# A change to a kernel

A Trainium2 kernel in raw Bass. Each change is traced through the code before it is run; then its result is given, and at the end why.

## The inputs

From the reference program:

~~~python
D_MODEL = 1024
BATCH = 1
SEQ = 512
DEPTH = 1
DEC_BATCH = 8
DEC_SEQ = 8
PAST_LEN = 2048
PAGE_SIZE = 128
A_GROUPS = ((128, 1), (512, 4), (2048, 16))
A_N_GROUPS = 3
A_HEADS = 8
A_HEAD_DIM = 64
A_WIDTH = A_HEADS * A_HEAD_DIM
A_STEPS = 128
A_BLOCK = 128
B_CHUNK = 128
B_GROUPS = 8
B_WIDTH = D_MODEL
B_GROUP_DIM = B_WIDTH // B_GROUPS
MOE_GROUPS = 4
MOE_EXPERTS_PER_GROUP = 4
MOE_EXPERTS = MOE_GROUPS * MOE_EXPERTS_PER_GROUP
MOE_TOP_K = 2
MOE_HIDDEN = 512
EPS = 1e-6
IN_COLS = 3 * A_N_GROUPS * A_WIDTH + 2 * B_WIDTH + 2 * D_MODEL
kernel_name = 'hybrid_dilated_attn_sgu_hmoe_step'
_drawn_inputs = setup_inputs
def setup_inputs(seed: int = 0) -> dict:
    key = jax.random.key(seed)
    ks = iter(jax.random.split(key, 40))
    def nrm(shape, scale):
        return jax.random.normal(next(ks), shape, jnp.float32) * scale
    L, D = DEPTH, D_MODEL
    x_prompt = nrm((BATCH, SEQ, D), 1.0)
    x_sample = nrm((DEC_BATCH, DEC_SEQ, D), 1.0)
    cache_kv_w128 = nrm((L, DEC_BATCH, min(A_GROUPS[0][0], PAST_LEN), 2, A_HEADS, A_HEAD_DIM), 1.0)
    cache_kv_w512 = nrm((L, DEC_BATCH, min(A_GROUPS[1][0], PAST_LEN), 2, A_HEADS, A_HEAD_DIM), 1.0)
    cache_kv_w2048 = nrm((L, DEC_BATCH, min(A_GROUPS[2][0], PAST_LEN), 2, A_HEADS, A_HEAD_DIM), 1.0)
    c_prompt = nrm((BATCH, D), 1.0)
    c_sample = nrm((DEC_BATCH, D), 1.0)
    return {
        'x_prompt': x_prompt,
        'x_sample': x_sample,
        'cache_kv_w128': cache_kv_w128,
        'cache_kv_w512': cache_kv_w512,
        'cache_kv_w2048': cache_kv_w2048,
        'c_prompt': c_prompt,
        'c_sample': c_sample,
        'w_ada': nrm((L, D, 6 * D), 0.5 * D ** -0.5),
        'b_ada': nrm((L, 6 * D), 0.02),
        'norm1_g': 1.0 + nrm((L, D), 0.05),
        'norm2_g': 1.0 + nrm((L, D), 0.05),
        'w_in': nrm((L, D, IN_COLS), D ** -0.5),
        'sgu_ln_g': 1.0 + nrm((L, B_WIDTH), 0.05),
        'sgu_ln_b': nrm((L, B_WIDTH), 0.02),
        'sgu_w': jnp.tril(nrm((L, B_GROUPS, B_CHUNK, B_CHUNK), B_CHUNK ** -0.5)),
        'sgu_b': 1.0 + nrm((L, B_GROUPS, B_CHUNK), 0.1),
        'w_pa': nrm((L, A_WIDTH, D), A_WIDTH ** -0.5),
        'w_pb': nrm((L, B_WIDTH, D), B_WIDTH ** -0.5),
        'w_o': nrm((L, D, D), D ** -0.5),
        'w_route_group': nrm((L, D, MOE_GROUPS), D ** -0.5),
        'b_route_group': nrm((L, MOE_GROUPS), 0.01),
        'w_route_expert': nrm((L, MOE_GROUPS, D, MOE_EXPERTS_PER_GROUP), D ** -0.5),
        'b_route_expert': nrm((L, MOE_GROUPS, MOE_EXPERTS_PER_GROUP), 0.01),
        'w_gate': nrm((L, MOE_EXPERTS, D, MOE_HIDDEN), D ** -0.5),
        'w_up': nrm((L, MOE_EXPERTS, D, MOE_HIDDEN), D ** -0.5),
        'w_down': nrm((L, MOE_EXPERTS, MOE_HIDDEN, D), MOE_HIDDEN ** -0.5),
        'normf_g': 1.0 + nrm((D,), 0.05),
        'w_ada_final': nrm((D, 2 * D), 0.5 * D ** -0.5),
        'b_ada_final': nrm((2 * D,), 0.02),
    }
def setup_inputs(seed=0):
    import zlib
    import numpy as np
    out = dict(_drawn_inputs(seed))
    spreads = {}
    factors = {'cache_kv_w128': 5.943,
     'cache_kv_w512': 2.905,
     'norm2_g': 3.394,
     'sgu_ln_b': 2.753,
     'sgu_b': 4.274,
     'b_route_group': 8.0,
     'b_route_expert': 8.0,
     'cache_kv_w2048': 4.329}
    for name, (base, spread) in spreads.items():
        noise = np.random.default_rng([zlib.crc32(name.encode()), seed]).standard_normal(out[name].shape)
        drawn = base * np.exp(spread * noise) if base else spread * noise
        out[name] = __import__('jax').numpy.asarray(drawn.astype(out[name].dtype))
    for name, factor in factors.items():
        out[name] = (out[name] * factor).astype(out[name].dtype)
    return out
~~~

## The kernel

This version passes the check below. Parts that the changes do not touch are left out, as marked.

~~~python
from contextlib import ExitStack
import numpy as np
import concourse.bass as bass
from concourse import mybir
F32 = mybir.dt.float32
F32R = mybir.dt.float32r
U32 = mybir.dt.uint32
ALU = mybir.AluOpType
ACT = mybir.ActivationFunctionType
AX = mybir.AxisListType
P = 128
D = 1024
KD = D // P
SEQ, NB, NT = 512, 8, 8
NS = NB * NT
TILES = 5
ROWS = [P] * 4 + [NS]
TOK = SEQ + NS
H, DH = 8, 64
# ... lines 20 to 23 left out
CH = 512
E_ALL, FF = 16, 512
CAP = 128
EROWS = 640
EPS = 1e-6
NEG = -1e30
SLOTS = 4
SLOT = 4096
HALF = SLOT // 2
# ... lines 33 to 42 left out
    at = 0
# ... lines 44 to 50 left out
def slopes():
    n = 24
    return np.exp2(-8.0 * np.arange(1, n + 1, dtype=np.float32) / np.float32(n)).reshape(3, 8).astype(np.float32)
def constants():
    c = np.zeros((P, CONST_W), np.float32)
    def put(name, rows, a):
        c[:rows, CST[name][0]:CST[name][1]] = a
    i = np.arange(P)
    put("ident", P, np.eye(P))
# ... lines 60 to 62 left out
    r = np.arange(NS)
    put("dmask", NS, (r % H)[:, None] == np.arange(AW)[None, :] // DH)
    put("seltok", NS, (r // H)[:, None] == np.arange(NT)[None, :])
    sel = np.zeros((4, 32, P + NS))
    sel[:, 0, :P] = 1
    sel[:, 1 + r // NT, P + r] = 1
    put("selmod", P, sel.reshape(P, P + NS))
    put("rep", NT, np.arange(NT)[:, None] == (r % NT)[None, :])
    put("blkt", NS, (r // NT)[:, None] == (r // NT)[None, :])
    put("iota", P, np.arange(16)[None, :])
    put("ebase", P, np.arange(16)[None, :] * EROWS)
    put("valid", P, (i[:, None] + P * np.arange(TILES)[None, :]) < TOK)
# ... lines 75 to 81 stand in the diff
    return a.reshape(P, 4 * TILES).astype(np.uint32)
def prompt_bias():
    s = slopes()
    q, k = np.arange(P)[:, None], np.arange(P)[None, :]
    out = np.full((4, P, H, P), NEG, np.float32)
    for kind, g, dist, ok in ((0, 0, q + P - k, k >= q), (1, 0, q - k, k <= q), (2, 1, 4 * (q - k), k <= q),
                              (3, 2, 4 * (q - k), (k <= q) & ((q - k) % 4 == 0))):
        dist = dist.astype(np.float32)
        for hp in range(H):
            out[kind, :, hp][ok] = -(s[g, head_of(hp)] * dist)[ok]
    return out
def sample_bias():
    s = slopes()
    out = np.full((NB, NS, 3, KEYS), NEG, np.float32)
    for g, dil in enumerate(DILS):
        for t in range(NT):
            for h in range(H):
                row = t * H + h
                c = np.arange(STEPS)
                j = (t + WINS[g] - (c * dil + t % dil)) // dil
                ok = (j >= 0) & (j <= STEPS)
                out[:, row, g, :STEPS][:, ok] = -(s[g, h] * (dil * j).astype(np.float32))[ok]
                for n in range(t + 1):
                    if (t - n) % dil == 0:
                        for b in range(NB):
                            out[b, row, g, STEPS + b * NT + n] = -(s[g, h] * np.float32(t - n))
    return out
def copy_keys(tp, KT, kt_read):
    def copy(eng, unit, b, x):
# ... lines 111 to 114 left out
        src = tp.bank(u).rearrange("p (k n) -> p k n", k=4)
        if tp.users[u] == "act":
            unit.activation(KT[:, n % 3, :, :], src, ACT.Copy).then_inc(tp.done(u), 1)
        else:
            unit.tensor_copy(KT[:, n % 3, :, :], src).then_inc(tp.done(u), 1)
    return copy
class Ring:
    def __init__(self, banks, filled, emptied_act, emptied_dve):
        self.banks, self.filled = banks, filled
# ... lines 124 to 136 left out
    def wait_filled(self, eng, m):
        eng.wait_ge(self.filled, m + 1)
    def done(self, m):
        return self.emptied[self.users[m]]
def build(nc, t, out):
    ctx = ExitStack()
    with ctx:
        def sem(name):
            return ctx.enter_context(nc.semaphore(name))
        def dram(name, shape, dt=F32):
            return nc.dram_tensor(name, shape, dt, kind="Internal").ap()
        ring_w = SLOTS * SLOT
        HT0 = ring_w
        MIX0 = HT0 + 2 * KD * TOK
        WK0 = MIX0 + TILES * D
# ... lines 152 to 154 left out
        arena = ctx.enter_context(nc.sbuf_tensor("arena", [P, STAT0 + 672], F32))
        cst = ctx.enter_context(nc.sbuf_tensor("cst", [P, CONST_W], F32))
        kept, stat = arena[:, KEPT0:STAT0], arena[:, STAT0:STAT0 + 672]
        psum = ctx.enter_context(nc.psum_tensor("psum", [P, 8, CH], F32))
# ... lines 159 to 169 left out
        def at(start, *shape):
            return shaped(arena[:, start:start + int(np.prod(shape))], shape)
        laid = {}
        def part(start, *shape):
            n = int(np.prod(shape))
            if (start, n) not in laid:
                laid[start, n] = nc.alloc_sbuf_tensor_at(f"part_{start}_{n}", [P, n], F32R, offset=base + 4 * start)
# ... lines 177 to 179 left out
        def slot(n):
            return at((n % SLOTS) * SLOT, SLOT)
        def half_slot(n):
            first = (n % SLOTS) * SLOT
            return at(first, 4, CH), *parts(first + HALF, first, 4, CH)
        hT, hT_lo = parts(HT0, HT0 + KD * TOK, KD, TOK)
        mix = at(MIX0, TILES, D)
# ... lines 187 to 190 left out
        mod = at(WK0, 3, 2, D)
        gain1 = at(WK0 + 4096, D)
        lng, lnb = at(WK0 + 5120, D), at(WK0 + 6144, D)
        x0 = at(WK0 + 7168, TILES, D)
        obT, obT_lo = parts(WK0, KEPT0, KD, TOK)
# ... lines 196 to 198 left out
        crow = at(MIX0, D)
        modrow = at(MIX0 + 1024, CH)
        modbias = at(MIX0 + 2048, CH)
        junk1 = at(MIX0 + 3072, D)
# ... lines 203 to 221 left out
        gain = at(WK0 + 6144, D)
        sga = at(WK0 + 7168, TILES, D)
# ... lines 224 to 226 left out
        hrow = at(MIX0, TILES, D)
        junk = at(KEPT0 + 6 * CH, D)
        h2T = at(HT0, KD, TOK)
# ... lines 230 to 238 left out
        slot_u = stat[:, 580:584].bitcast(U32).rearrange("p (b n) -> p b n", b=2)
        dest_u = stat[:, 584:588].bitcast(U32).rearrange("p (b n) -> p b n", b=2)
        RT0 = KEPT0 + 6 * CH + D
# ... lines 242 to 246 left out
        sc5, id5, e1m, e2m = (rt(260 + 5 * n, TILES) for n in range(4))
        pick, m1, m2, mask, place = (rt(280 + 80 * n, TILES, 16) for n in range(5))
        rowf = rt(680, 2, TILES)
        tmp5 = rt(690, TILES, 4, 4)
        MOE_SLOTS = 6
        TAIL0 = MOE_SLOTS * SLOT
        xg = at(TAIL0, 2, D)
        yb = at(TAIL0 + 2 * D, 2, D)
        acT, acT_lo = parts(TAIL0 + 4 * D, TAIL0 + 4 * D + CH, 4, P)
        sg, ac = at(TAIL0 + 5 * D, CH), at(TAIL0 + 5 * D + CH, CH)
        xgT, xgT_lo = parts(KEPT0, KEPT0 + 2 * D, 2, KD, P)
# ... lines 258 to 265 stand in the diff
        mv = stat[:, 240:250].rearrange("p (i n) -> p i n", i=TILES)
        nmin = stat[:, 176:208].rearrange("p (i h) -> p i h", i=4)
        fw, fd = (stat[:, a:a + 96].rearrange("p (i g h) -> p i g h", i=4, g=3) for a in (312, 408))
        KV_OUTS = [4, 4 + 10, 4 + 10 + 10]
        const_in, x_in, c_in = sem("const_in"), sem("x_in"), sem("c_in")
        slot_in = [sem(f"slot_in{i}") for i in range(SLOTS)]
        mm_filled, mm_act, mm_dve = sem("mm_filled"), sem("mm_act"), sem("mm_dve")
        tp_filled, tp_act, tp_dve = sem("tp_filled"), sem("tp_act"), sem("tp_dve")
        act_step, dve_step, pool_step = sem("act_step"), sem("dve_step"), sem("pool_step")
        silu_done = sem("silu_done")
        hi_done, lo_done = sem("hi_done"), sem("lo_done")
        turned_hi = sem("turned_hi")
        row_out, mod_in = sem("row_out"), sem("mod_in")
        ada_read, ada_out = sem("ada_read"), sem("ada_out")
        rowbias_in = [sem(f"rowbias_in{n}") for n in range(2)]
        q_zero, gain_used = sem("q_zero"), sem("gain_used")
        bias_zero, mix_out, mix_back = sem("bias_zero"), sem("mix_out"), sem("mix_back")
        bias_in, rowbias_zero = sem("bias_in"), sem("rowbias_zero")
        o_out = [sem(f"o_out{i}") for i in range(2)]
        stat_set = sem("stat_set")
        gain_in, sq_done, var_done, sqrt_done, hn_done = (sem(n) for n in (
            "gain_in", "sq_done", "var_done", "sqrt_done", "hn_done"))
        sgu_in, ln_in, lnvar, lnsqrt, vn_done, vout = (sem(n) for n in (
            "sgu_in", "ln_in", "lnvar", "lnsqrt", "vn_done", "vout"))
        sb_in = [sem(f"sb_in{i}") for i in range(2)]
        q_spread, kt_read, s_max, s_exp, p_ready = (sem(n) for n in (
            "q_spread", "kt_read", "s_max", "s_exp", "p_ready"))
        def pair(name):
            return [sem(f"{name}{n}") for n in range(2)]
        half_in = [sem(f"half_in{n}") for n in range(MOE_SLOTS)]
# ... lines 296 to 303 stand in the diff
        pool_turn, all_loaded = sem("pool_turn"), sem("all_loaded")
        x1_in, x1_done, h2_done, rt_in, rt_exp_in, rt_exp, mask_done, rows_done, zero_out, tok_out = (
            sem(n) for n in ("x1_in", "x1_done", "h2_done", "rt_in", "rt_exp_in", "rt_exp", "mask_done", "rows_done",
                             "zero_out", "tok_out"))
        hn_scaled, vn_scaled, h2_scaled, y_scaled = (sem(n) for n in ("hn_scaled", "vn_scaled", "h2_scaled", "y_scaled"))
        y1_scaled = sem("y1_scaled")
        sq2, var2, sqrt2 = sem("sq2"), sem("var2"), sem("sqrt2")
        h2_out = sem("h2_out")
        kv_out, abias_in, scored, exped, oin_in, lse_dif, lse_exp, oc_done = (
            sem(n) for n in ("kv_out", "abias_in", "scored", "exped",
                             "oin_in", "lse_dif", "lse_exp", "oc_done"))
        mm = Ring([psum[:, b, :] for b in range(5)], mm_filled, mm_act, mm_dve)
        ada_bank = psum[:, 5, :]
        tp = Ring([psum[:, b, :] for b in (6, 7)], tp_filled, tp_act, tp_dve)
# ... lines 318 to 370 left out
        modp, mods = dram("modp", (2, 3 * D)), dram("mods", (2, NS, 3 * D))
        mixd = dram("mixd", (TOK, D))
        h2d = dram("h2d", (TOK, D))
        yd = dram("yd", (2 * TOK + CAP, D))
        slots_d = dram("slots_d", (E_ALL * EROWS + CAP, 2), U32)
# ... lines 376 to 386 left out
        def put(name, last, *srcs):
            S0.setdefault(name, []).extend(range(len(stream), len(stream) + len(srcs)))
            stream.extend(srcs)
            slot_last.extend(last)
            split.extend([False] * len(srcs))
        def put_chunks(name, last, w, js, between=None):
            for j, pair_ in zip(js, last):
# ... lines 394 to 400 left out
        def tile_by_tile(name):
            last = projected(name, 2)
            return [(last[0][1],) * 2, last[1]]
        def put_ada(G, count):
            w, _, col = ada[G]
            for _ in range(count):
# ... lines 407 to 414 left out
        for g in range(3):
            for j, x in enumerate("qkw"):
# ... lines 417 to 422 left out
        def kv_slots(b, kv, last):
            put(f"{'KV'[kv]}{b}", last, [(slice(0, 1), keys_of(b, kv, 0)), (slice(1, 5), keys_of(b, kv, 1))],
# ... lines 425 to 436 left out
        N_SLOTS = len(stream)
        slot_total, totals = [], [0] * SLOTS
        for n, src in enumerate(stream):
            totals[n % SLOTS] += 16 * (len(src) if isinstance(src, list) else 1)
            slot_total.append(totals[n % SLOTS])
        halves_to = [sum(split[:n + 1]) for n in range(N_SLOTS)]
# ... lines 443 to 448 left out
        PAIRS = E_ALL // 2
        def rounds_of(eng):
            tp.wait_emptied(eng, tp.first["pos"])
            return eng.value_load(rounds_u[0:1, 0:1], min_val=1, max_val=EROWS // CAP)
        def prime(eng, *sems):
            for s in sems:
                eng.sem_inc(s, 1)
        block = ctx.enter_context(nc.Block())
        def wait_slot_read(eng, n):
            last = slot_last[n]
            if isinstance(last, tuple):
                eng.wait_ge(ada_read, last[1] + 1)
            else:
                eng.wait_ge(mm_filled, last + 1)
        def store_rows(eng, G):
            eng.wait_ge(ada_out, G + 1)
            for j in range(4):
                r, at_ = 4 * (G - 1) + j, 32 * j
                cols = slice((r % 6) * CH, (r % 6 + 1) * CH)
                eng.dma_start(modp[r // 6:r // 6 + 1, cols], row_a[at_:at_ + 1, :]).then_inc(row_out, 16)
                eng.dma_start(mods[r // 6].rearrange("(b t) n -> b t n", t=NT)[:, :, cols],
                              row_a[at_ + 1:at_ + 9, :].unsqueeze(1).to_broadcast([NB, NT, CH])).then_inc(row_out, 16)
        @block.sync
        def _(sp):
            for n, src in enumerate(stream):
                if n >= SLOTS:
                    wait_slot_read(sp, n - SLOTS)
                if split[n]:
                    sp.dma_start(half_slot(n)[0], src).then_inc(slot_in[n % SLOTS], 16)
                else:
                    for part_, a in src if isinstance(src, list) else [(slice(0, src.shape[1]), src)]:
                        dst = slot(n).rearrange("p (k n) -> p k n", n=a.shape[-1])[:, part_, :]
                        sp.dma_start(dst, a).then_inc(slot_in[n % SLOTS], 16)
                for G in range(1, 4):
                    if n == S0[f"ada{G}"][-1] + SLOTS + 1:
                        store_rows(sp, G)
            def load(w, e, at_, h):
                src = w[bass.ds(e, 1)] if at_ < 4 else w[bass.ds(e, 1), :, h * CH:(h + 1) * CH]
# ... lines 487 to 512 stand in the diff
            pool.dma_start(crow[0:1, :], t["c_prompt"]).then_inc(c_in, 16)
            pool.dma_start(crow[1:1 + NB, :], t["c_sample"]).then_inc(c_in, 16)
            pool.dma_start(cst[:, :], t["consts"]).then_inc(const_in, 16)
            pool.dma_start(x0[:, 0:4, :], t["x_prompt"][0].rearrange("(i p) d -> p i d", p=P)).then_inc(x_in, 16)
            pool.dma_start(x0[0:NS, 4, :], t["x_sample"].rearrange("b t d -> (b t) d")).then_inc(x_in, 16)
            pool.dma_start(gain1, t["norm1_g"].partition_broadcast(P)).then_inc(gain_in, 16)
            def load_biases(dst, G, signal):
                _, b, col = ada[G]
                for j in range(4):
                    c0 = col * ADA_COLS + j * CH
                    pool.dma_start(dst[32 * j:32 * j + 9, :], b[c0:c0 + CH].rearrange("(a n) -> a n", a=1
                                                                                     ).partition_broadcast(9)
# ... lines 525 to 532 left out
            def load_modulation(norm):
                pool.wait_ge(row_out, 32 * (8, 12)[norm])
                for v, which in enumerate((2, 0, 1)):
                    cols = slice(v * D, (v + 1) * D)
# ... lines 537 to 548 left out
            def add_shift(i, x, shift, scaled, done):
                n = ROWS[i]
                pool.wait_ge(scaled, i + 1)
                nc.gpsimd.tensor_tensor(x[0:n, :], x[0:n, :], shift[0:n, :], ALU.add).then_inc(done, 1)
# ... lines 553 to 562 left out
            for g in range(3):
# ... lines 564 to 577 left out
                for part, src in ((0, kn), (1, vn)):
                    for i in range(4):
# ... lines 580 to 582 left out
                        pool.dma_start(rows[:, part * AW:(part + 1) * AW], src[:, i, :]).then_inc(kv_out, 16)
# ... lines 584 to 608 left out
            pool.dma_start(mix[0:NS, 4, :], mixd[SEQ:TOK]).then_inc(mix_back, 16)
# ... lines 610 to 620 left out
            for k in range(2):
                for i in range(TILES):
                    n = ROWS[i]
                    pool.indirect_dma_start(slots_d, bass.IndirectOffsetOnAxis(ap=row_u[0:n, k, i:i + 1], axis=0),
                                            tok_u[0:n, k, i, :], None).then_inc(tok_out, 16)
            pool.wait_ge(tok_out, 16 * 2 * TILES)
            pool.wait_ge(h2_out, 16 * TILES)
            rounds = rounds_of(pool)
            def waited():
                pool.sem_inc(pool_turn, 1)
            def fetch(it, par, turned):
                row = ((it % PAIRS) * 2 + par) * EROWS + (it // PAIRS) * CAP
                pool.dma_start(slot_u[:, par, :], slots_d[bass.ds(row, CAP), :]).then_inc(idx_in[par], 16)
                pool.wait_ge(idx_in[par], it * 16 + 16)
                if turned is not None:
# ... lines 636 to 652 stand in the diff
            fetch(0, 1, None)
            load_modulation(1)
            with pool.Fori(0, rounds * PAIRS) as it:
                for par in range(2):
                    pool.wait_ge(xg_in[par], it * 16 + 16)
                    fetch(it + 1, par, it * 4 + 2 * par + 2)
                    scatter(it, par)
            for par in range(2):
                pool.wait_ge(xg_in[par], rounds * (PAIRS * 16) + 16)
                pool.wait_ge(y_out[par], rounds * (PAIRS * 16) + 16)
            waited()
            def load_outputs(i):
                n = ROWS[i]
                pool.dma_start(yg[0:n, i, :, :], yd[2 * i * P:2 * (i * P + n), :].rearrange("(p k) n -> p k n", k=2)
# ... lines 667 to 680 left out
        def _(pe):
            used = [0]
            def slot_wait(n):
                pe.wait_ge(slot_in[n % SLOTS], slot_total[n])
            def transposes(first, u, n, pieces):
                tp.wait_empty(pe, first + u)
                bank = tp.bank(first + u)
                for k, a in enumerate(pieces):
# ... lines 689 to 694 left out
            def three_passes(out_, hi, lo, w_hi, w_lo, start, stop):
                nc.tensor.matmul(out_, hi, w_hi, start=start, stop=False)
                nc.tensor.matmul(out_, hi, w_lo, start=False, stop=False)
                last_product[0] = nc.tensor.matmul(out_, lo, w_hi, start=False, stop=stop)
            def tally(signal):
                last_product[0].then_inc(signal, 1)
# ... lines 701 to 716 left out
            def half_product(name, lhs, j, g, half, i):
                n = S0[name][2 * j + half]
                half_wait(n)
                _, w_hi, w_lo = half_slot(n)
# ... lines 721 to 723 left out
                for k in range(4):
                    hi, lo = ((x[:, 4 * half + k, SEQ:TOK] if i == 4 else perm(x[:, 4 * half + k, :], g, i))
                              for x in lhs)
                    three_passes(mm.bank(m)[0:ROWS[i], :], hi, lo, w_hi[:, k, :], w_lo[:, k, :],
                                 half == 0 and k == 0, half == 1 and k == 3)
                if half == 1:
                    tally(mm_filled)
            def turn_and_project(turned, src, name, lhs, ready):
                for i in range(TILES + 1):
                    if i < TILES:
                        ready(i)
                        for half in range(2):
                            transposes(tp.first[turned], 2 * i + half, ROWS[i],
                                       [src[0:ROWS[i], i, (4 * half + k) * P:(4 * half + k + 1) * P] for k in range(4)])
# ... lines 738 to 796 left out
            def tile_scores(g, i, keys):
                for kk, kt in enumerate(keys):
# ... lines 799 to 807 left out
            def tile_values(g, i, keys):
# ... lines 809 to 818 left out
                for hp in range(H):
# ... lines 820 to 822 left out
                    for kk, kt in enumerate(keys):
# ... lines 824 to 827 left out
            for g in range(3):
# ... lines 829 to 831 left out
                for j, src in enumerate((qn, kn)):
                    mm.wait_emptied(pe, mm.first[f"{'qk'[j]}{g}"] + TILES - 1)
                    for i in range(TILES):
                        transposes(tp.first[f"qk{g}"], TILES * j + i, ROWS[i],
                                   [src[0:ROWS[i], i, k * P:(k + 1) * P] for k in range(4)])
# ... lines 837 to 962 left out
            for i in range(TILES + 1):
                for e in range(min(i, TILES - 1) + 1 if i < TILES else TILES):
                    own_tile = e == i
                    last = e == min(i, TILES - 1)
                    ins = nc.tensor.matmul(tp.bank(m)[:, 16 * i:16 * i + 16], c_("before") if own_tile else c_("ones"),
                                           mask[:, e, :], start=(e == 0), stop=last)
            ins.then_inc(tp_filled, 1)
            rounds = rounds_of(pe)
            X, GATE, UP, AT, Y = (psum[:, 0, :], psum[:, 1, :]), psum[:, 2, :], psum[:, 3, :], psum[:, 4, :], (
                psum[:, 5, :], psum[:, 6, :])
            ident = c_("ident")
            mm.wait_emptied(pe, len(mm.users) - 1)
            tp.wait_emptied(pe, len(tp.users) - 1)
            def turn_tokens(par, n, it, c):
                if c == 0:
                    pe.wait_ge(xg_in[par], it * 16 + 16)
                if n is not None:
                    pe.wait_ge(x_lo, n * 2 + c - 1)
                for k in range(4):
# ... lines 982 to 1000 stand in the diff
                    ins = nc.tensor.transpose(AT[:, k * P:(k + 1) * P], ac[:, k * P:(k + 1) * P], ident)
                ins.then_inc(at_filled, 1)
            def down(n, split_to):
# ... lines 1004 to 1026 stand in the diff
            def own(ins):
                steps[0] += 1
                ins.then_inc(act_step, 1)
                act.wait_ge(act_step, steps[0])
            def empty(ring, m, dst, n, func, scale=1.0, cols=CH, src=None):
                ring.wait_filled(act, m)
                nc.scalar.activation(dst, ring.bank(m)[0:n, 0:cols] if src is None else src, func,
                                     scale=scale).then_inc(ring.done(m), 1)
            parted = [0]
            def split_to(last):
                for n in range(parted[0], min(last + 1, N_SLOTS)):
                    if split[n]:
                        raw, hi, _ = half_slot(n)
                        act.wait_ge(slot_in[n % SLOTS], slot_total[n])
                        nc.scalar.activation(hi, raw, ACT.Copy).then_inc(hi_done, 1)
                    parted[0] = n + 1
            def turn_hi(first, u, n, dst):
                tp.wait_filled(act, first + u)
                nc.scalar.activation(dst, tp.bank(first + u)[:, 0:4 * n].rearrange("p (k n) -> p k n", k=4),
                                     ACT.Copy).then_inc(turned_hi, 1)
            def turn_in(first, u, n, dst):
                m = first + u
                empty(tp, m, dst, P, ACT.Copy, src=tp.bank(m)[:, 0:4 * n].rearrange("p (k n) -> p k n", k=4))
# ... lines 1050 to 1062 left out
            for s in range(2):
                w = (P, NS)[s]
                for j in range(2):
                    m = mm.first[f"shift{s}"] + j
                    empty(mm, m, mod[0:w, 0, s, j * CH:(j + 1) * CH], w, ACT.Copy)
            split_to(S0["v"][3])
# ... lines 1069 to 1072 left out
            for j in range(2):
                split_to(S0["v"][3] + 2 * j)
# ... lines 1075 to 1077 left out
            split_to(S0["u"][3])
            act.wait_ge(lnvar, 1)
            nc.scalar.activation(lnr, lnr, ACT.Sqrt).then_inc(lnsqrt, 1)
            for j in range(2):
                split_to(S0["u"][3] + 2 * j)
# ... lines 1083 to 1086 left out
            for j in range(2):
                split_to(S0["gb"][3] + 2 * j)
# ... lines 1089 to 1096 left out
            split_to(S0["q0"][1])
            def copy_q(g):
                for i in range(TILES):
                    n = ROWS[i]
                    if i == 2:
                        split_to(S0[f"k{g}"][0])
                    empty(mm, mm.first[f"q{g}"] + i, qn[0:n, i, :], n, ACT.Copy, scale=DH ** -0.5)
# ... lines 1104 to 1117 left out
            for g in range(3):
                split_to(S0[f"k{g}"][1])
                split_to(S0[f"w{g}"][1])
                if g:
                    act.wait_ge(kv_out, 16 * KV_OUTS[g - 1])
                for i in range(TILES):
# ... lines 1124 to 1126 left out
                    ins = nc.scalar.activation(vn[:, i, :] if i < 4 else vs[0:NS, g, :], mm.bank(m)[0:n, :], ACT.Copy)
                    ins.then_inc(mm.done(m), 1)
                for j, (dst, keep) in enumerate(((qT, qTs), (kT, kTs))):
# ... lines 1130 to 1134 left out
                for i in range(1, 4):
                    turned(*tiles[i - 1])
                    if i == 2 and g < 2:
                        split_to(S0[f"q{g + 1}"][1])
# ... lines 1139 to 1146 left out
            for b in range(NB + 2):
                if b == NB:
                    split_to(S0["ga0"][1])
# ... lines 1150 to 1153 left out
                if b >= 2:
                    u = tp.first[f"ot{b - 2}"]
                    tp.wait_filled(act, u)
                    nc.scalar.activation(oT[:, :, SEQ + (b - 2) * NT:SEQ + (b - 1) * NT],
                                         tp.bank(u)[:, 0:4 * NT].rearrange("p (j n) -> p j n", j=4),
                                         ACT.Copy).then_inc(tp_act, 1)
# ... lines 1160 to 1169 left out
                if b == NB:
                    split_to(S0["ga1"][1])
# ... lines 1172 to 1175 left out
            split_to(S0["pa"][0])
            sigmoid_a(1)
            split_to(S0["wo"][2])
# ... lines 1179 to 1182 left out
            split_to(S0["wo"][3])
# ... lines 1184 to 1202 left out
            rounds = rounds_of(act)
            def high(at_, loads):
                raw, hi, _ = expert_half(at_)
                act.wait_ge(half_in[at_], loads)
                nc.scalar.activation(hi, raw, ACT.Copy).then_inc(e_hi, 1)
            def tokens_high(par, n, c):
                act.wait_ge(x_filled, n * 2 + c + 1 if n is not None else c + 1)
                nc.scalar.activation(xgT[:, par, 4 * c:4 * c + 4, :],
                                     psum[:, c, :].rearrange("p (k n) -> p k n", k=4), ACT.Copy).then_inc(x_hi, 1)
            def hidden_high(n):
                act.wait_ge(at_filled, n + 1)
                nc.scalar.activation(acT, psum[:, 4, :].rearrange("p (k n) -> p k n", k=4), ACT.Copy).then_inc(at_hi, 1)
            def silu(n):
# ... lines 1216 to 1241 stand in the diff
                    n = ROWS[i]
                    act.wait_ge(yg_in[i % 2], 16 * (i // 2 + 1))
                    nc.scalar.activation(yg[0:n, i, 0, :], yg[0:n, i, 0, :], ACT.Copy,
                                         scale=w1[0:n, i:i + 1]).then_inc(y1_scaled, 1)
                if i:
                    n = ROWS[i - 1]
                    act.wait_ge(x2_done, i)
                    if i > 1:
                        act.wait_ge(sq3, i - 1)
                    nc.scalar.activation(junk_end[0:n, :], x1[0:n, i - 1, :], ACT.Square,
                                         accum_out=ss[0:n, i - 1:i]).then_inc(sq3, 1)
# ... lines 1253 to 1255 left out
        def _(dve):
# ... lines 1257 to 1263 left out
            def split_to(last):
                for n in range(parted[0], min(last + 1, N_SLOTS)):
# ... lines 1266 to 1287 left out
            V.tensor_scalar(rs, ss, 1.0 / D, EPS, ALU.mult, ALU.add).then_inc(var_done, 1)
# ... lines 1289 to 1303 left out
            for i in range(TILES):
# ... lines 1305 to 1309 left out
                if i < 2:
                    split_to(S0["v"][i])
            turn_tile_lo("h", TILES - 1, hT, hT_lo)
            split_to(S0["u"][1])
# ... lines 1314 to 1321 left out
            split_to(S0["u"][3])
# ... lines 1323 to 1347 left out
            split_to(S0["gb"][3])
# ... lines 1349 to 1362 left out
            for j in range(2):
                split_to((S0["pb"][3], S0["q0"][1])[j])
# ... lines 1365 to 1396 left out
            split_to(S0["k0"][1])
            dve.wait_ge(mix_out, 16 * TILES)
            for g in range(3):
                split_to(S0[f"k{g}"][1])
                if g:
                    dve.wait_ge(kv_out, 16 * KV_OUTS[g - 1])
                for i in range(TILES):
                    n = ROWS[i]
                    m = mm.first[f"k{g}"] + i
                    if i == 2:
                        split_to(S0[f"w{g}"][0])
                    mm.wait_filled(dve, m)
                    V.tensor_copy(kn[0:n, i, :], mm.bank(m)[0:n, :]).then_inc(mm_dve, 1)
                split_to(S0[f"w{g}"][1])
# ... lines 1411 to 1413 left out
                for i in range(1, 4):
                    add_bias(*GT[4 * g + i])
                    if i == 2 and g < 2:
                        split_to(S0[f"q{g + 1}"][1])
                    copy_out(g, i - 1)
                    if i == 3 and g < 2:
                        split_to(S0[f"k{g + 1}"][0])
# ... lines 1421 to 1476 left out
            for b in range(NB + 1):
                if b == NB:
                    split_to(S0["ga0"][1])
# ... lines 1480 to 1503 left out
                if b == NB:
                    place_exponentials(NB - 1)
                    split_to(S0["ga1"][1])
# ... lines 1507 to 1525 left out
            split_to(S0["wo"][1])
# ... lines 1527 to 1548 left out
            def variance(i):
                dve.wait_ge(sq2, i + 1)
                V.tensor_scalar(rs[:, i:i + 1], ss[:, i:i + 1], 1.0 / D, EPS, ALU.mult, ALU.add).then_inc(var2, 1)
# ... lines 1552 to 1557 left out
            for j in range(2):
                split_to(S0["wo"][3])
# ... lines 1560 to 1627 left out
            own(V.tensor_scalar(sc5, c_("iota")[:, 0:TILES], float(CAP), rounds_f, ALU.mult, ALU.is_lt))
# ... lines 1629 to 1631 left out
            for k, mk in enumerate((m1, m2)):
                own(V.tensor_tensor(pick, place, mk, ALU.mult))
                own(V.tensor_reduce(rowf[:, k, :], pick, AX.X, ALU.add))
            V.tensor_copy(row_u, rowf).then_inc(rows_done, 1)
            rounds = rounds_of(dve)
            def low(at_, made):
                raw, hi, lo = expert_half(at_)
                dve.wait_ge(e_hi, made)
                V.tensor_tensor(lo, raw, hi, ALU.subtract).then_inc(e_lo, 1)
            def tokens_low(par, n, c):
                dve.wait_ge(x_hi, n * 2 + c + 1 if n is not None else c + 1)
                V.tensor_tensor(xgT_lo[:, par, 4 * c:4 * c + 4, :], psum[:, c, :].rearrange("p (k n) -> p k n", k=4),
                                xgT[:, par, 4 * c:4 * c + 4, :], ALU.subtract).then_inc(x_lo, 1)
            def hidden_low(n):
                dve.wait_ge(at_hi, n + 1)
# ... lines 1647 to 1677 stand in the diff
                y1, y2 = yg[0:n, i, 0, :], yg[0:n, i, 1, :]
                x = x1[0:n, i, :]
                dve.wait_ge(y1_scaled, i + 1)
                own(V.scalar_tensor_tensor(out=y1, in0=y2, scalar=w2[0:n, i:i + 1], in1=y1, op0=ALU.mult, op1=ALU.add))
                own(V.tensor_tensor(y1, y1, mod[0:n, 2, s, :], ALU.mult))
                V.tensor_tensor(x, x, y1, ALU.add).then_inc(x2_done, 1)
            def last_norm(i):
                n, s = ROWS[i], i // 4
                x = x1[0:n, i, :]
                dve.wait_ge(sqrt3, i + 1)
                own(V.reciprocal(rs[0:n, i:i + 1], rs[0:n, i:i + 1]))
                V.scalar_tensor_tensor(out=x, in0=x, scalar=rs[0:n, i:i + 1], in1=mod[0:n, 1, s, :],
                                       op0=ALU.mult, op1=ALU.mult).then_inc(y_scaled, 1)
            for i in range(TILES + 1):
# ... lines 1692 to 1695 left out
                if i < TILES:
                    n = ROWS[i]
                    dve.wait_ge(sq3, i + 1)
                    V.tensor_scalar(rs[0:n, i:i + 1], ss[0:n, i:i + 1], 1.0 / D, EPS, ALU.mult, ALU.add).then_inc(var3, 1)
_INS = ["x_prompt", "x_sample", "cache_kv_w128", "cache_kv_w512", "cache_kv_w2048", "c_prompt", "c_sample", "w_ada",
        "b_ada", "norm1_g", "norm2_g", "w_in", "sgu_ln_g", "sgu_ln_b", "sgu_w", "sgu_b", "w_pa", "w_pb", "w_o",
        "w_route_group", "b_route_group", "w_route_expert", "b_route_expert", "w_gate", "w_up", "w_down", "normf_g",
        "w_ada_final", "b_ada_final"]
_OUTS = [(1, SEQ, D), (NB, NT, D)] + [(1, 1, min(w, SEQ), 2, H, DH) for w in WINS] + [(1, NB, NT, 2, H, DH)] * 3 + [
    (1, NB, NT, D)]
def kernel(**inputs):
# ... lines 1707 to 1718 left out
    outs = [nc.dram_tensor(f"out_{i}_dram", s, _mybir.dt.float32, kind="ExternalOutput").ap() for i, s in enumerate(_OUTS)]
# ... lines 1720 to 1725 left out
    return tuple(r.results[0][f"out_{i}_dram"] for i in range(len(_OUTS)))
~~~

## The check

Each version is built for the chip and then run in the instruction-level simulator with its race detector on. The run must end, and the outputs must be finite and agree with the reference within bounds. A version can fail by a data race, a semaphore race, a deadlock, NaN or inf, wrong values, a read of memory that it has not written, or a refusal by the build. The simulator fills memory that was never written with NaN and refuses most reads of bytes that still belong to an earlier tile. The race detector takes semaphore waits and drains, with what follows from them, as order. Queue order serves between TensorE's matmuls and transposes, except in the row-tile case below; on another engine it does not order a compute instruction's write after an earlier compute instruction's read, whatever the distance. It also counts as data races, when nothing orders them, two engines on one PSUM bank and 32-partition quadrant, reads included; two matmuls from different row tiles of one tiling mode into one bank and quadrant; and two Pool instructions in which different Q7 cores both read or both write the same 16 partitions, the cores being counted from each operand's start partition. A wait on an engine's compute instruction covers its earlier compute instructions. Most reads of SBUF or PSUM bytes last written under another tensor's name are refused, padding included.

## Change 1, to the kernel above

~~~diff
--- before.py
+++ after.py
@@ -75,7 +75,7 @@
     return c
 def empty_slots():
     row = np.arange(E_ALL * EROWS + CAP, dtype=np.uint32)
-    return np.stack([0 * row, 2 * TOK + row % CAP], axis=1).astype(np.uint32)
+    return np.stack([0 * row + TOK, 0 * row + 2 * TOK], axis=1).astype(np.uint32)
 def token_places():
     tok = np.arange(P)[:, None] + P * np.arange(TILES)[None, :]
     a = np.stack([np.stack([tok, 2 * tok + k], axis=-1) for k in range(2)], axis=1)
@@ -258,8 +258,8 @@
         def expert_half(n):
             first = n * SLOT
             return at(first, 4, CH), *parts(first + HALF, first, 4, CH)
-        yg = at(0, TILES, 2, D)
-        junk_end = at(TILES * 2 * D, D)
+        yg = at(4 * SLOT, TILES, 2, D)
+        junk_end = at(4 * SLOT + TILES * 2 * D, D)
         sgubT, sgubTs = stat[:, 640:648], stat[:, 648:656]
         ss, rs, lnr = stat[:, 152:157], stat[:, 160:165], stat[:, 168:173]
         bns = stat[:, 176:236].rearrange("p (i n) -> p i n", i=TILES)
@@ -296,8 +296,8 @@
         idx_in, xg_in, dest_in, y_out = pair("idx_in"), pair("xg_in"), pair("dest_in"), pair("y_out")
         x_filled, x_hi, x_lo, gate_read, gate_filled, sg_done, up_read, up_filled, ac_done = (sem(n) for n in (
             "x_filled", "x_hi", "x_lo", "gate_read", "gate_filled", "sg_done", "up_read", "up_filled", "ac_done"))
-        at_filled, at_hi, at_lo, y0_filled, y1_filled, y_act, y_dve, e_hi, e_lo = (sem(n) for n in (
-            "at_filled", "at_hi", "at_lo", "y0_filled", "y1_filled", "y_act", "y_dve", "e_hi", "e_lo"))
+        at_filled, at_hi, at_lo, y0_filled, y1_filled, y0_out, y1_out, e_hi, e_lo = (sem(n) for n in (
+            "at_filled", "at_hi", "at_lo", "y0_filled", "y1_filled", "y0_out", "y1_out", "e_hi", "e_lo"))
         sq3, var3, sqrt3, y_done, y_final = (sem(n) for n in ("sq3", "var3", "sqrt3", "y_done", "y_final"))
         yg_in = pair("yg_in")
         x2_done = sem("x2_done")
@@ -487,26 +487,25 @@
                 src = src.rearrange("a (k p) n -> p (a k) n", p=P)
                 src = src[:, 4 * h:4 * h + 4, :] if at_ < 4 else src
                 sp.dma_start(expert_half(at_ + h)[0], src).then_inc(half_in[at_ + h], 16)
-            for h in range(2):
-                last = max(n for n in range(N_SLOTS) if n % SLOTS == h)
+            for at_ in range(4):
+                last = max(n for n in range(N_SLOTS) if n % SLOTS == at_)
                 wait_slot_read(sp, last)
-                load(t["w_gate"][0], 0, 0, h)
-            for n in range(N_SLOTS - SLOTS, N_SLOTS):
-                wait_slot_read(sp, n)
+                load(t[("w_gate", "w_up")[at_ // 2]][0], 0, at_ - at_ % 2, at_ % 2)
             rounds = rounds_of(sp)
             with sp.Fori(0, rounds * PAIRS) as it:
                 def pair_loads(w, at_, read, n, e):
                     for h in range(2):
                         sp.wait_ge(read[h], n)
                         load(w, e, at_, h)
-                e = (it % PAIRS) * 2
                 for par in range(2):
                     n = it * 2 + par
-                    pair_loads(t["w_up"][0], 2, (up_read, up_filled), n + 1, e + par)
-                    pair_loads(t["w_down"][0], 4, (y0_filled, y1_filled), n + 1, e + par)
-                    pair_loads(t["w_gate"][0], 0, (gate_read, gate_filled), n + 1, e + 1 if par == 0 else ((it + 1) % PAIRS) * 2)
-            for h in range(2):
-                sp.wait_ge(half_in[h], rounds * (32 * PAIRS) + 16)
+                    e = (it % PAIRS) * 2 + par
+                    after = (it % PAIRS) * 2 + 1 if par == 0 else ((it + 1) % PAIRS) * 2
+                    pair_loads(t["w_gate"][0], 0, (gate_read, gate_filled), n + 1, after)
+                    pair_loads(t["w_down"][0], 4, (y0_filled, y1_filled), n + 1, e)
+                    pair_loads(t["w_up"][0], 2, (up_read, up_filled), n + 1, after)
+            for at_ in range(4):
+                sp.wait_ge(half_in[at_], rounds * (32 * PAIRS) + 16)
             sp.sem_inc(all_loaded, 1)
         @block.gpsimd
         def _(pool):
@@ -636,17 +635,18 @@
                     pool.wait_ge(x_filled, turned)
                 waited()
                 pool.indirect_dma_start(xg[:, par, :], None, h2d, bass.IndirectOffsetOnAxis(
-                    ap=slot_u[:, par, 0:1], axis=0)).then_inc(xg_in[par], 16)
+                    ap=slot_u[:, par, 0:1], axis=0), bounds_check=TOK - 1, oob_is_err=False).then_inc(xg_in[par], 16)
             def scatter(it, par):
                 row = ((it % PAIRS) * 2 + par) * EROWS + (it // PAIRS) * CAP
                 pool.dma_start(dest_u[:, par, :], slots_d[bass.ds(row, CAP), :]).then_inc(dest_in[par], 16)
                 pool.wait_ge(dest_in[par], it * 16 + 16)
-                pool.wait_ge(y_act, it * 2 + par + 2)
-                pool.wait_ge(y_dve, it * 2 + par + 2)
+                pool.wait_ge(y0_out, it * 2 + par + 2)
+                pool.wait_ge(y1_out, it * 2 + par + 2)
                 pool.wait_ge(y_out[1 - par], it * 16 + 16 if par == 0 else it * 16 + 32)
                 waited()
                 pool.indirect_dma_start(yd, bass.IndirectOffsetOnAxis(ap=dest_u[:, par, 1:2], axis=0),
-                                        yb[:, par, :], None).then_inc(y_out[par], 16)
+                                        yb[:, par, :], None, bounds_check=2 * TOK - 1, oob_is_err=False
+                                        ).then_inc(y_out[par], 16)
             for par in range(2):
                 pool.dma_start(yd[2 * TOK + par:2 * TOK + par + 1, :], h2d[par:par + 1, :]).then_inc(y_out[par], 16)
             fetch(0, 0, None)
@@ -982,19 +982,13 @@
                     ins = nc.tensor.transpose(X[c][:, k * P:(k + 1) * P],
                                               xg[:, par, (4 * c + k) * P:(4 * c + k + 1) * P], ident)
                 ins.then_inc(x_filled, 1)
-            def hidden(par, bank, at_, split_to, read, filled):
-                for h in range(2):
-                    pe.wait_ge(e_lo, split_to + h)
-                    _, w_hi, w_lo = expert_half(at_ + h)
-                    for k in range(4):
-                        three_passes(bank, xgT[:, par, 4 * h + k, :], xgT_lo[:, par, 4 * h + k, :], w_hi[:, k, :],
-                                     w_lo[:, k, :], h == 0 and k == 0, h == 1 and k == 3)
-                    tally((read, filled)[h])
-            def gate(par, n, split_to):
-                pe.wait_ge(x_lo, n * 2 + 2)
-                hidden(par, GATE, 0, split_to, gate_read, gate_filled)
-            def up(par, split_to):
-                hidden(par, UP, 2, split_to, up_read, up_filled)
+            def hidden(par, bank, at_, h, split_to, done):
+                pe.wait_ge(e_lo, split_to)
+                _, w_hi, w_lo = expert_half(at_ + h)
+                for k in range(4):
+                    three_passes(bank, xgT[:, par, 4 * h + k, :], xgT_lo[:, par, 4 * h + k, :], w_hi[:, k, :],
+                                 w_lo[:, k, :], h == 0 and k == 0, h == 1 and k == 3)
+                tally(done)
             def turn_hidden(n):
                 pe.wait_ge(ac_done, n + 1)
                 for k in range(4):
@@ -1004,23 +998,30 @@
                 pe.wait_ge(at_lo, n + 1)
                 for c in range(2):
                     pe.wait_ge(e_lo, split_to + c)
-                    pe.wait_ge((y_act, y_dve)[c], n + 1)
+                    pe.wait_ge((y0_out, y1_out)[c], n + 1)
                     _, w_hi, w_lo = expert_half(4 + c)
                     for k in range(4):
                         three_passes(Y[c], acT[:, k, :], acT_lo[:, k, :], w_hi[:, k, :], w_lo[:, k, :], k == 0, k == 3)
                     tally((y0_filled, y1_filled)[c])
-            prime(pe, up_read, up_filled, y0_filled, y1_filled)
+            prime(pe, y0_filled, y1_filled)
             for c in range(2):
                 turn_tokens(0, None, 0, c)
+            pe.wait_ge(x_lo, 2)
+            hidden(0, GATE, 0, 0, 1, gate_read)
+            hidden(0, GATE, 0, 1, 2, gate_filled)
             with pe.Fori(0, rounds * PAIRS) as it:
                 for par in range(2):
                     n, after = it * 2 + par, (1, it) if par == 0 else (0, it + 1)
-                    gate(par, n, n * 6 + 1)
-                    up(par, n * 6 + 3)
-                    turn_tokens(after[0], n + 1, after[1], 0)
+                    for c in range(2):
+                        turn_tokens(after[0], n + 1, after[1], c)
+                    hidden(par, UP, 2, 0, n * 6 + 3, up_read)
+                    hidden(par, UP, 2, 1, n * 6 + 4, up_filled)
+                    pe.wait_ge(x_lo, n * 2 + 4)
+                    pe.wait_ge(sg_done, n + 1)
+                    hidden(after[0], GATE, 0, 0, n * 6 + 5, gate_read)
                     turn_hidden(n)
-                    turn_tokens(after[0], n + 1, after[1], 1)
-                    down(n, n * 6 + 5)
+                    hidden(after[0], GATE, 0, 1, n * 6 + 6, gate_filled)
+                    down(n, n * 6 + 7)
         @block.scalar
         def _(act):
             steps = [0]
@@ -1216,26 +1217,30 @@
                 act.wait_ge(gate_filled, n + 1)
                 nc.scalar.activation(sg, psum[:, 2, :], ACT.Silu).then_inc(sg_done, 1)
             def result(par, n, it):
-                act.wait_ge(y0_filled, n + 2)
                 act.wait_ge(y_out[par], it * 16 + 16)
-                nc.scalar.activation(yb[:, par, 0:CH], psum[:, 5, :], ACT.Copy).then_inc(y_act, 1)
-            prime(act, y_act)
+                for c, (filled, out_) in enumerate(((y0_filled, y0_out), (y1_filled, y1_out))):
+                    act.wait_ge(filled, n + 2)
+                    nc.scalar.activation(yb[:, par, c * CH:(c + 1) * CH], psum[:, 5 + c, :], ACT.Copy).then_inc(out_, 1)
+            prime(act, y0_out, y1_out)
             for c in range(2):
                 tokens_high(0, None, c)
                 high(c, 16)
+            for at_ in (2, 3):
+                high(at_, 16)
+            silu(0)
             with act.Fori(0, rounds * PAIRS) as it:
                 for par in range(2):
                     n = it * 2 + par
-                    high(2, n * 16 + 16)
-                    high(3, n * 16 + 16)
-                    silu(n)
+                    for c in range(2):
+                        tokens_high(1 - par, n + 1, c)
+                    high(0, n * 16 + 32)
+                    high(1, n * 16 + 32)
                     high(4, n * 16 + 16)
                     high(5, n * 16 + 16)
-                    high(0, n * 16 + 32)
-                    tokens_high(1 - par, n + 1, 0)
                     hidden_high(n)
-                    tokens_high(1 - par, n + 1, 1)
-                    high(1, n * 16 + 32)
+                    high(2, n * 16 + 32)
+                    silu(n + 1)
+                    high(3, n * 16 + 32)
                     result(par, n, it)
             for i in range(TILES + 1):
                 if i < TILES:
@@ -1647,31 +1652,27 @@
                 V.tensor_tensor(acT_lo, psum[:, 4, :].rearrange("p (k n) -> p k n", k=4), acT,
                                 ALU.subtract).then_inc(at_lo, 1)
             def gated(n):
-                dve.wait_ge(up_filled, n + 2)
+                dve.wait_ge(up_filled, n + 1)
                 dve.wait_ge(sg_done, n + 1)
                 V.tensor_tensor(ac, psum[:, 3, :], sg, ALU.mult).then_inc(ac_done, 1)
-            def result(par, n, it):
-                dve.wait_ge(y1_filled, n + 2)
-                dve.wait_ge(y_out[par], it * 16 + 16)
-                V.tensor_copy(yb[:, par, CH:D], psum[:, 6, :]).then_inc(y_dve, 1)
-            prime(dve, y_dve)
             for c in range(2):
                 tokens_low(0, None, c)
                 low(c, c + 1)
+            for at_ in (2, 3):
+                low(at_, at_ + 1)
             with dve.Fori(0, rounds * PAIRS) as it:
                 for par in range(2):
                     n = it * 2 + par
-                    low(2, n * 6 + 3)
-                    low(3, n * 6 + 4)
-                    low(4, n * 6 + 5)
+                    for c in range(2):
+                        tokens_low(1 - par, n + 1, c)
+                    low(0, n * 6 + 5)
+                    low(1, n * 6 + 6)
+                    low(4, n * 6 + 7)
                     gated(n)
-                    tokens_low(1 - par, n + 1, 0)
+                    low(5, n * 6 + 8)
                     hidden_low(n)
-                    tokens_low(1 - par, n + 1, 1)
-                    low(5, n * 6 + 6)
-                    low(0, n * 6 + 7)
-                    low(1, n * 6 + 8)
-                    result(par, n, it)
+                    low(2, n * 6 + 9)
+                    low(3, n * 6 + 10)
             scale_gain(1)
             def add_experts(i):
                 n, s = ROWS[i], i // 4
~~~

### Trace

1. Hunks in order.
- `empty_slots` fills unused entries with token `TOK` = 576 and destination `2 * TOK` = 1152.
- `yg` moves to 4*SLOT = 16384, and `junk_end` moves with it, behind it.
- `y_act`/`y_dve` become `y0_out`/`y1_out`.
- SP prefetches gate and up weights into expert slots 0 to 3 and reorders its loop.
- Gather and scatter gain `bounds_check` with `oob_is_err=False`.
- PE runs gate one expert ahead.
- ACT takes both halves of `result`, and `silu(n + 1)` moves.
- DVE loses `result` and reorders `low`.

2. Weight counters. ACT's prologue makes 4 highs (slots 0, 1, 2, 3). Each trip then makes slots 0, 1, 4, 5, 2, 3, as counts 6n+5 to 6n+10. DVE waits `low(0, n * 6 + 5)`, 1 at +6, 4 at +7, 5 at +8, 2 at +9, 3 at +10: a match. PE asks UP(n) at 6n+3 and 6n+4 (n=0: 3, 4, the prologue), gate(n+1) at 6n+5 and 6n+6, and down at 6n+7 and 6n+8. UP(n+1) at 6n+9 agrees with slot 2.

3. Loads. `high(0, n * 16 + 32)` needs the second load of slot 0 at n=0. SP issues it at `gate_read` >= 1, which the PE prologue supplies. The down loads wait `y0_filled` >= n+1, primed to 1. The up loads wait `up_read` >= n+1, now unprimed, and UP(0) gives 1, so the removed prime agrees with `gated` waiting `up_filled` n+1. The final SP wait, 32*PAIRS*rounds+16, equals 2*PAIRS*rounds+1 loads of 16. Overwriting raw or hi follows PE's last product on that half, which itself waited `e_lo`.

4. Can the early up loads hit live ring data? `wait_slot_read(sp, last)` is taken for the last stream entry of each of the four ring slots, the same bytes as expert slots 0 to 3. Other uses of those bytes late in the kernel are in left-out lines, so nothing more can be said.

5. PSUM in trip n.
- Banks 0 and 1: `turn_tokens` waits `x_lo` 2n+1 and 2n+2, the DVE reads of tokens n.
- Bank 2: gate(n+1) waits `sg_done` n+1, which is silu(n)'s read.
- Bank 3: UP(n) follows `ac_done` n, waited by `turn_hidden(n - 1)`.
- Bank 4: `turn_hidden(n)` follows `at_lo` n, waited in down(n-1).
- Banks 5 and 6: down waits `y0_out`/`y1_out` n+1, the ACT reads of n-1.

No two engines are left on one bank.

6. SBUF reuse. Is `sg` overwritten too early by silu(n+1)? It waits `gate_filled` n+2. That product stands after `turn_hidden(n)`, whose `ac_done` n+1 means DVE has read `sg`. `ac`: gated(n) waits `up_filled` n+1, behind PE's transposes of n-1. `xgT[1-par]`: ACT waits `x_filled` 2n+3, behind UP(n-1). `acT`: `at_filled` n+1 stands behind down(n-1). Each is closed by a wait.

7. Deadlock walk, n=0. PE turns tokens 1 (`xg_in[1]` is 16 from `fetch(0, 1, None)`), then runs UP(0). ACT makes tokens 1 high, then slots 0, 1, 4, 5. DVE reaches `gated(0)` after low 4, with `up_filled` 1. PE does gate(1) half 0, turns hidden, does half 1, then down after low 5 and `hidden_low`. ACT's slot 2 load needs `up_read` 1, already made. `result` waits `y0_filled` 2. At n=1 PE wants `xg_in[0]` 32, from `fetch(1, 0, 2)`, issued before scatter(0,0). Middle trips repeat this. The last trip's extra tokens and weights are fetched and awaited. There is no cycle.

8. The moved `yg`, 16384 to 26624, covers expert slots 4 and 5 and all of `xg`; `junk_end`, 26624 to 27648, covers `yb[0]`. The last scatter waits both Y outputs, hence PE's last down and every earlier PE read of `xg`. Pool then waits both `xg_in` and both `y_out` before loading. Slots 0 to 3, still being filled by the spare prefetch, are now clear of `yg`. This is ordered.

9. The scatter's skip. Real rows have destinations 0 to 1151, and 1152 exceeds `2 * TOK - 1`, so it is dropped. The read-back covers `yd` rows below 1152 only, each owned by a real token. No loss is seen.

10. The gather's skip: what is in `xg` where the index is 576? It exceeds `TOK - 1`, so such a row is not written. Formerly the empty entry was token 0, and all 128 rows were filled. There are 576*2 = 1152 assignments over 16 experts, 72 on average, against CAP = 128. Part-filled blocks are therefore certain, and an expert's rows past its count keep old bytes. The spare fetch after the last round can be almost entirely skipped.

11. Do those rows matter numerically? A token row feeds only its own column of `xgT` and its own row of `yb`, and its result is dropped. Finite stale rows would be harmless. The reads themselves still happen: `nc.tensor.transpose(X[c]..., xg[:, par, ...], ident)` takes all 128 partitions.

12. Who last wrote those bytes? `xg` starts at TAIL0 = 6*4096 = 24576, so `xg[0]` is 24576 to 25600. HT0 = 16384 and KD*TOK = 4608, so `hT_lo` is 20992 to 25600 and `xg[0]` is its tail. `hT_lo` comes from `parts`, whose storage is a separately named tensor, `part_{start}_{n}`, while `xg` is a view of `arena`. `h2T` ends at 20992, expert slot 5 ends at 24576, and `hrow` begins at 25600, so none of these rewrites the range under `arena`. `xg[1]`, 25600 to 26624, lies on `hrow` tile 0, which is `arena`.

13. Does any added line fill `xg` first? The diff adds no memset, and before `fetch(0, 0, None)` only the two `yd` priming copies stand. Buffers placed in left-out lines could have rewritten 24576 to 25600 under `arena`, but no printed line does. The Trainium skill does not say whether rows skipped by a bounds check count as written. By what the lines show, the first `turn_tokens(0, None, 0, c)` reads rows the gather left out, with bytes last written as `hT_lo` or never rewritten.

14. Weighing. Counters, banks, reuse and the moved `yg` all close. The open fault is the unfilled rows of `xg[0]`, met at the first transposes on every schedule once expert 0 has fewer than 128 tokens. The forecast is a refused read of bytes still belonging to another tensor. The remaining doubt is an unseen rewrite of that range, or skipped rows being counted as written.

Verdict before the run: it reads memory that it has not written, or goes out of bounds (chance of passing: 36 in 100).

### Result

The version passed the check.

## Why change 1 passed

A near version failed with a data race:

~~~text
RaceCondition: Single-core race (core 0)
WRITE(arena) without proper synchronization with prior op WRITE(part_8192_2048_82) which is DVE instruction #809, but this WRITE is only synchronized with DVE instructions through #808. The current op is SDMA packets on SWDGE queue 0 (qPoolDynamic) engines 0,1,2,3,4,5,6,7,8,9,10,11,12,13,14,15 (#199 on engine 0).
Prior Instruction I-9093 : DVE TensorTensor wait:S[e_hi]>=R[DVE_tmp_9090] out=[dt.float32r@part_8192_2048_82_set:[[2048, 128], [1, 2048]]] in=[dt.float32@arena_set+8192:[[51704, 128], [1, 2048]], dt.float32r@part_10240_2048_81_set:[[2048, 128], [1, 2048]]] op=AluOpType.subtract  update:S[e_lo]++1
[cut]
~~~

From that version to this one:

~~~diff
--- before.py
+++ after.py
@@ -259,6 +259,6 @@
             first = n * SLOT
             return at(first, 4, CH), *parts(first + HALF, first, 4, CH)
-        yg = at(0, TILES, 2, D)
-        junk_end = at(TILES * 2 * D, D)
+        yg = at(4 * SLOT, TILES, 2, D)
+        junk_end = at(4 * SLOT + TILES * 2 * D, D)
         sgubT, sgubTs = stat[:, 640:648], stat[:, 648:656]
         ss, rs, lnr = stat[:, 152:157], stat[:, 160:165], stat[:, 168:173]
@@ -484,7 +484,5 @@
                         store_rows(sp, G)
             def load(w, e, at_, h):
-                pair, odd = e
-                src = w.rearrange("(a b) m n -> a b m n", b=2)[bass.ds(pair, 1), odd]
-                src = src if at_ < 4 else src[:, :, h * CH:(h + 1) * CH]
+                src = w[bass.ds(e, 1)] if at_ < 4 else w[bass.ds(e, 1), :, h * CH:(h + 1) * CH]
                 src = src.rearrange("a (k p) n -> p (a k) n", p=P)
                 src = src[:, 4 * h:4 * h + 4, :] if at_ < 4 else src
@@ -493,5 +491,5 @@
                 last = max(n for n in range(N_SLOTS) if n % SLOTS == at_)
                 wait_slot_read(sp, last)
-                load(t[("w_gate", "w_up")[at_ // 2]][0], (0, 0), at_ - at_ % 2, at_ % 2)
+                load(t[("w_gate", "w_up")[at_ // 2]][0], 0, at_ - at_ % 2, at_ % 2)
             rounds = rounds_of(sp)
             with sp.Fori(0, rounds * PAIRS) as it:
@@ -502,7 +500,8 @@
                 for par in range(2):
                     n = it * 2 + par
-                    after = (it % PAIRS, 1) if par == 0 else ((it + 1) % PAIRS, 0)
+                    e = (it % PAIRS) * 2 + par
+                    after = (it % PAIRS) * 2 + 1 if par == 0 else ((it + 1) % PAIRS) * 2
                     pair_loads(t["w_gate"][0], 0, (gate_read, gate_filled), n + 1, after)
-                    pair_loads(t["w_down"][0], 4, (y0_filled, y1_filled), n + 1, (it % PAIRS, par))
+                    pair_loads(t["w_down"][0], 4, (y0_filled, y1_filled), n + 1, e)
                     pair_loads(t["w_up"][0], 2, (up_read, up_filled), n + 1, after)
             for at_ in range(4):
~~~

The weakest place is where the final read-back of `yd` lays `yg`. The reordered loop prefetches gate and up weights for a trip past the last, whose up product never runs, so DVE's last trip ends with `low(2, n * 6 + 9)` and `low(3, n * 6 + 10)`. No one waits on those two: the last `down` stops at `e_lo` n*6+8.

Pool's order comes through `y_out`, `y0_out`/`y1_out` and `down`, so it covers DVE only up to the last awaited step. With `yg = at(0, ...)`, words 0 to 10240, Pool's loads overlay the low half of slot 2, words 8192 to 10240. The message names that DVE subtract on `part_8192_2048_82` as #809, with order only through #808.

The line `yg = at(4 * SLOT, TILES, 2, D)` moves the rows to 16384 to 26624: slots 4 and 5, whose lows `down` awaits, and `xg`. `junk_end` takes `yb[0]`, which Pool's `y_out` wait frees.

In the earlier kernel `yg` at 0 was safe: DVE's `result` came after `low(0, ...)` and `low(1, ...)`, so `y_dve` covered them, and slots 2 and 3 had no spare load. The deciding rule, in the check's text, is that a wait on an engine's compute instruction covers its earlier compute instructions; it does not cover later ones.

On a chip. No chip run of this version is shown, and a pass in the simulator leaves that open.

The trace in hindsight. Steps 13 and 14 went wrong; the layout in step 12 recounts correctly. Step 13 took "no printed line does" as evidence that rows skipped by the gather are refused when read, though it admitted that neither the rewriting lines nor the treatment of skipped rows was known. That could support a doubt, not the leading forecast. The pass shows that the read was not refused; whether an unseen write or the gather's accounting explains it, the printed material does not say. Step 11's account of harmless finite rows agrees with the pass.

Step 8 reached the right place and the right verdict, but for a partial reason: it spoke of slots "still being filled by the spare prefetch". SP's four `half_in` waits and `all_loaded` concern those fills, though no printed line waits on `all_loaded`. What remained open was DVE's later write, `low(2, n * 6 + 9)`, and comparing it with `down`'s highest wait, n*6+8, would have shown why `yg` had to leave word 0. The other counters recount correctly.

To carry over. When a loop is changed to prefetch for a trip that never runs, list the last trip's writes that no consumer awaits, and check that any buffer laid there afterwards avoids their bytes or waits for them.
